# A change to a kernel

A Trainium2 kernel in Tile. Each change is traced through the code before it is run; then its result is given, and at the end why.

## The inputs

From the reference program:

~~~python
D_MODEL = 1024
BATCH = 1
SEQ = 256
DEPTH = 1
HEAD_DIM = 64
MIX_WIDTH = D_MODEL
ATTN_HEADS = 6
ATTN_KV_HEADS = 2
ATTN_GROUP = ATTN_HEADS // ATTN_KV_HEADS
ATTN_WIDTH = ATTN_HEADS * HEAD_DIM
ATTN_KV_WIDTH = ATTN_KV_HEADS * HEAD_DIM
WINDOW = 128
BLOCK_Q = 128
N_BUCKETS = 32
MAX_EXACT = N_BUCKETS // 2
MAX_DISTANCE = WINDOW
RWKV_HEADS = 6
RWKV_HEAD_DIM = 64
RWKV_WIDTH = RWKV_HEADS * RWKV_HEAD_DIM
D_DECAY_LORA = 32
D_AAA_LORA = 32
D_MV_LORA = 16
D_GATE_LORA = 64
RWKV_SHIFT_COLS = 3 * RWKV_WIDTH + D_DECAY_LORA + D_AAA_LORA + D_GATE_LORA
MEM_TOKENS = 256
MEM_HEADS = 4
MEM_WIDTH = MIX_WIDTH - ATTN_WIDTH - RWKV_WIDTH
IN_BASE = ATTN_WIDTH + 2 * ATTN_KV_WIDTH + RWKV_SHIFT_COLS + MEM_WIDTH
D_FF = 2816
CONV_WIDTH = 3
EPS = 1e-6
GN_EPS = 64e-5
L2_EPS = 1e-12
MOBA_HEADS = 8
MOBA_HEAD_DIM = 64
MOBA_BLOCK = 256
MOBA_TOPK = 3
MOBA_Q_CHUNK = 64
DIFF_HEADS = 4
DIFF_HEAD_DIM = 64
ATTN_Q_BLOCK = 128
ROPE_THETA = 10000.0
N_GROUPS = 4
EXPERT_TOPK = 2
def setup_inputs(seed=0):
    out = dict(first_inputs(seed))
    for name, value in second_inputs(seed + 1).items():
        if name != "x":
            out[name + "_2"] = value
    return out
def setup_inputs(seed=0):
    import zlib
    import numpy as np
    out = dict(_drawn_inputs(seed))
    spreads = {}
    factors = {'attn_q_norm': 3.748,
     'attn_k_norm': 3.945,
     'attn_sinks': 8.0,
     'rwkv_w2': 2.744,
     'rwkv_k_k': 3.917,
     'rwkv_ln_b': 7.286,
     'mem_norm_g': 5.857,
     'mem_q_norm': 8.0,
     'mem_k_norm': 8.0,
     'conv_b': 3.394,
     'b_ada_2': 3.362,
     'norm1_g_2': 8.0,
     'lambda_q1_2': 8.0,
     'lambda_k1_2': 8.0,
     'lambda_q2_2': 3.106,
     'lambda_k2_2': 7.409,
     'diff_subln_g_2': 8.0,
     'norm2_g_2': 7.447,
     'b_group_2': 8.0,
     'b_expert_2': 22.271,
     'final_g_2': 8.266}
    for name, (base, spread) in spreads.items():
        noise = np.random.default_rng([zlib.crc32(name.encode()), seed]).standard_normal(out[name].shape)
        drawn = base * np.exp(spread * noise) if base else spread * noise
        out[name] = jnp.asarray(drawn.astype(out[name].dtype))
    for name, factor in factors.items():
        out[name] = (out[name] * factor).astype(out[name].dtype)
    return out
~~~

## The kernel

This version passes the check below. Parts that the changes do not touch are left out, as marked.

~~~python
import math
from contextlib import ExitStack
import numpy as np
import concourse.bass as bass
import concourse.tile as tile
from concourse import mybir
F32 = mybir.dt.float32
F32R = mybir.dt.float32r
BF = mybir.dt.bfloat16
I32 = mybir.dt.int32
U32 = mybir.dt.uint32
AF = mybir.ActivationFunctionType
OP = mybir.AluOpType
AX = mybir.AxisListType
PS = bass.MemoryType.PSUM
T = 256
D = 1024
NE = 32
CAP = 32
EG = 4
OC = 64
NMORE = 9
NRAW = 6
# ... lines 24 to 31 stand in the diff
SEQ = "PMMMPMMMPMMDGMMDGDDGDDDBGBD"
SQ = 1
E4 = 3
EA = 1
E1 = ()
E2 = 0
E3 = 1
FB = 22
LAM_INIT = 0.8 - 0.6 * math.exp(-0.3 * 0)
HEADS = [0, 2, 4, 1, 3, 5]
def _layout(parts):
    at, n = {}, 0
    for name, w in parts:
        at[name] = (n, n + w)
        n += w
    return at, n
MPAR, NMPAR = _layout([("relb", 6), ("w2", 384), ("lw", 384)])
PAR, NPAR = _layout([
    ("mix_g", 8), ("mem_g", 8), ("ffn_g", 8), ("n1_g", 8), ("mu", 10), ("a0", 3), ("k_k", 3), ("k_a", 3),
    ("r_k", 3), ("ln_w", 3), ("ln_b", 3), ("subln", 1), ("gq", 1), ("gk", 1), ("mgq", 1), ("mgk", 1),
    ("c", 8), ("sinks", 6), ("b_rt", 40), ("conv_b", 44), ("conv_w", 132), ("lam", 256),
])
MCST, NMCST = _layout([("tri", 256), ("gmask", 512), ("lev", 384), ("sel", 2), ("hot", 383)])
# ... lines 55 to 59 left out
def consts_of_shapes():
    a, am = np.zeros((128, NCST), np.float32), np.zeros((128, NMCST), np.float32)
    def put(name, v):
        z, (lo, hi) = (a, CST[name]) if name in CST else (am, MCST[name])
        v = np.asarray(v, np.float32)
        z[:v.shape[0], lo:hi] = v.reshape(v.shape[0], hi - lo)
# ... lines 66 to 110 left out
def pack_params(p):
    a, am = np.zeros((128, NPAR), np.float32), np.zeros((128, NMPAR), np.float32)
    def put(name, v, rows=128):
        z, (lo, hi) = (a, PAR[name]) if name in PAR else (am, MPAR[name])
        z[:rows, lo:hi] = np.asarray(v).reshape(rows, hi - lo)
    def cols(v):
        return np.asarray(v).reshape(-1, 128).T
    put("mix_g", cols(p["mix_norm_g"]))
    put("mem_g", cols(p["mem_norm_g"]))
    put("ffn_g", cols(p["ffn_norm_g"]))
    put("n1_g", cols(p["norm1_g_2"]))
    put("mu", cols(p["rwkv_mu"]))
    put("a0", cols(p["rwkv_a0"]))
    put("k_k", cols(p["rwkv_k_k"]))
    put("k_a", cols(p["rwkv_k_a"]))
    put("r_k", cols(p["rwkv_r_k"]))
    put("ln_w", cols(p["rwkv_ln_w"]))
    put("ln_b", cols(p["rwkv_ln_b"]))
    put("subln", cols(p["diff_subln_g_2"]))
    for name, key in (("gq", "attn_q_norm"), ("gk", "attn_k_norm"), ("mgq", "mem_q_norm"), ("mgk", "mem_k_norm")):
        put(name, np.tile(np.asarray(p[key]).reshape(-1), 2))
    put("c", cols(p["c_2"]))
# ... lines 133 to 135 left out
    put("conv_b", cols(p["conv_b"]))
# ... lines 137 to 139 left out
    lo, hi = MPAR["lw"]
    am[32:64, lo:hi] = np.asarray(p["rwkv_a2"])[0]
    am[64:128, lo:hi] = np.asarray(p["rwkv_g2"])[0]
# ... lines 143 to 146 left out
def body(tc, I, O, dbg=None):
    nc = tc.nc
    dbg = dbg or {}
    with ExitStack() as ctx:
        _body(ctx, tc, nc, I, O, dbg)
def _body(ctx, tc, nc, I, O, dbg):
    V, A, P, SY, G = nc.vector, nc.scalar, nc.tensor, nc.sync, nc.gpsimd
    def pool(stack, name, bufs=1, **kw):
# ... lines 155 to 158 left out
    small = pool(ctx, "small", 3)
# ... lines 160 to 162 left out
    ks, nk = _layout([("cst", NCST), ("par", NPAR), ("row1", D), ("row2", D), ("row0", D),
# ... lines 164 to 169 left out
    x = pool(stx, "xs").tile([128, 2, D], F32, name="x")
    SY.dma_start(cst[:, :128], I["consts"][:, :128])
    for t in range(2):
        SY.dma_start(x[:, t, :], I["x"][0, t * 128:t * 128 + 128, :])
    SY.dma_start(cst[:, 128:], I["consts"][:, 128:])
    SY.dma_start(par, I["pars"])
    hst = ExitStack()
    hip = pool(hst, "his")
    raws = [keep.tile([128, 2048], F32, name=f"raw{i}") for i in range(NRAW)]
    ring = {"raw": list(raws), "hi": [hip.tile([128, 2048], F32R, name=f"hi{i}") for i in range(NHIS)]}
    def slot(k):
        ring[k].append(ring[k].pop(0))
        return ring[k][-1]
    mixc = {}
    def C(name):
        z, (lo, hi) = (cst, CST[name]) if name in CST else (mixc["c"], MCST[name])
        return z[:, lo:hi]
    def R(name, n=None):
        z, (lo, hi) = (par, PAR[name]) if name in PAR else (mixc["p"], MPAR[name])
        return z[:, lo:hi] if n is None else z[:, lo + n:lo + n + 1]
    ident, ones = C("ident"), C("ones")
    turn = {"bank": False, "row": 0, "load": None}
    def row():
        turn["row"] += 1
        return part[f"row{turn['row'] % 3}"]
    def broadcast_row(src, name):
        z = row()
        with tc.issue_after(turn["load"]):
            SY.dma_start(z, src.to_broadcast([128, D]))
        return z
    def dump(name, ap):
        if name in dbg:
            SY.dma_start(dbg[name], ap)
    def pt(name="pt"):
        return psm.tile([128, 512], F32, name=name, tag="ps")
    def at(name="at"):
        return acc.tile([128, 512], F32, name=name, tag="acc")
    def rsqrt(y, v, n, scale=1.0):
        w, u = (small.tile([128, n], F32, name=k, tag=f"{k}{n}") for k in ("rs_w", "rs_u"))
        V.tensor_scalar(y.bitcast(I32), v.bitcast(I32), -0.5, float(0x5f3759df), op0=OP.mult, op1=OP.add)
        V.tensor_tensor(w, y, y, op=OP.mult)
        V.tensor_tensor(w, w, v, op=OP.mult)
        V.scalar_tensor_tensor(w, w, -10.0 / 3, w, op0=OP.add, op1=OP.mult)
        V.scalar_tensor_tensor(u, w, 5.0, y, op0=OP.add, op1=OP.mult)
        V.tensor_tensor(w, u, u, op=OP.mult)
        V.scalar_tensor_tensor(w, w, -0.5 * 0.375 ** 3 * scale, v, op0=OP.mult, op1=OP.mult)
        V.scalar_tensor_tensor(y, w, 1.5 * 0.375 * scale, u, op0=OP.add, op1=OP.mult)
    def squares(ssq, src, n):
        for t in range(2):
            junk = small.tile([128, 512], F32, name="junk", tag="junk", bufs=2)
# ... lines 220 to 224 left out
    def square_sums():
        return small.tile([128, 2, 2], F32, name="ssq", tag="ssq")
    def token_rstd(src, ssq):
# ... lines 228 to 231 left out
        ms = small.tile([128, 2], F32, name="ms", tag="ms")
        V.scalar_tensor_tensor(ms, ssq[:, 0, :], D * 1e-6, ssq[:, 1, :], op0=OP.add, op1=OP.add)
        r = small.tile([128, 2], F32, name="rstd", tag="rstd")
        rsqrt(r, ms, 2, math.sqrt(D))
        return r
    def transposed_split(pl, tmp, src, gain, bias, name, j0=0):
        hi = pl.tile([128, 8, T], F32R, name=name + "h", tag="xTh")
        lo = pl.tile([128, 8, T], F32R, name=name + "l", tag="xTl")
        for jj in range(4):
            p = pt()
# ... lines 242 to 246 left out
            for k in range(2):
                j = 2 * jj + k
                split_scaled(tmp, pv[:, k, :], gain[:, j:j + 1], None if bias is None else bias[:, j:j + 1],
                             hi[:, j, :], lo[:, j, :])
        return chunks(hi), chunks(lo)
    def chunks(z):
        return [z[:, k, :] for k in range(z.shape[1])]
    def split_scaled(pl, src, gain, bias, hi, lo):
        if bias is None:
            A.activation(hi, src, AF.Copy, scale=gain)
            V.scalar_tensor_tensor(lo, src, gain, hi.bitcast(F32), op0=OP.mult, op1=OP.subtract)
        else:
            f = pl.tile([128, T], F32, name="sps", tag="sps", bufs=2)
            A.activation(f, src, AF.Identity, bias=bias, scale=gain)
            V.tensor_copy(hi, f)
            V.tensor_tensor(lo, f, hi.bitcast(F32), op=OP.subtract)
    def norm_xT(pl, src, gain, bias, name, ssq=None):
        with ExitStack() as st:
            tmp = pool(st, "norm_" + name)
            r = token_rstd(src, ssq)
            xn = src if name == "m" else tmp.tile([128, 2, D], F32, name=name + "n", tag="xn")
            for n in range(2):
                f = slice(n * 512, n * 512 + 512)
                turn["xn"] = V.tensor_scalar(xn[:, 0, f], src[:, 0, f], r[:, 0:1], None, op0=OP.mult).ins
                if name in "fi":
                    A.activation(xn[:, 1, f], src[:, 1, f], AF.Copy, scale=r[:, 1:2])
                else:
                    turn["xn"] = V.tensor_scalar(xn[:, 1, f], src[:, 1, f], r[:, 1:2], None, op0=OP.mult).ins
            return transposed_split(pl, tmp, xn, gain, bias, name)
    def hold(later, ins):
        tc.add_manual_dep(later, ins.name, mybir.DependencyInfo(mybir.DependencyClass.Sync, mybir.DependencyReason.DATA),
                          reason="memory is short before")
    def piece(srcs, J, behind=None, rest=(), first=0):
        w = sum(s.shape[-1] for s in srcs)
        out, n = [], max(1, 1024 // w)
        m = 2048 // (n * w) * n
        for i0 in range(first, J, m):
            i1 = min(J, i0 + m)
            rv = slot("raw")[:, :(i1 - i0) * w].rearrange("p (j f) -> p j f", f=w)
            c = 0
            for s in srcs:
                turn["load"] = SY.dma_start(rv[:, :, c:c + s.shape[-1]], s[:, i0:i1, :]).ins
                if behind is not None:
                    hold(turn["load"], behind)
                c += s.shape[-1]
            for j0 in range(i0, i1, n):
                k = min(n, i1 - j0)
                hl = slot("hi")
                hv, lv = (z[:, :k * w].rearrange("p (j f) -> p j f", j=k) for z in (hl[:, :1024], hl[:, 1024:]))
                rh = rv[:, j0 - i0:j0 - i0 + k, :]
                A.activation(hv, rh, AF.Copy)
                (G if j0 in rest else V).tensor_tensor(lv, rh, hv.bitcast(F32), op=OP.subtract)
                out.append((j0, k, hv, lv))
        return out
    def raw_piece(src, J, w):
        out, m = [], 2048 // w
        for i0 in range(0, J, m):
            rv = slot("raw").rearrange("p (j f) -> p j f", f=w)
# ... lines 305 to 307 left out
    def cols(w, a, b):
        return w.rearrange("(j p) n -> p j n", p=128)[:, :, a:b]
    def token_major(xs, ws, w, off=0, start=True, stop=True, dst=None):
        dst = dst or [at() for _ in range(2)]
        for i in range(len(ws)):
            for t in range(2):
                tile_major(xs, ws, w, dst, t, i, i + 1, off, start, stop)
        return dst
    def tile_major(xs, ws, w, dst, t, i0, i1, off=0, start=True, stop=True):
        xh, xl = xs
        d, ts = dst[t][:, :w], slice(t * 128, (t + 1) * 128)
# ... lines 319 to 327 left out
    def feature_major(xs, ws, nb, off=0, alloc=None, each=1):
# ... lines 329 to 352 left out
    def heads(ap, d=64):
        return ap.rearrange("p (h d) -> p h d", d=d)
    def pairs(ap):
        return ap.rearrange("p (c h d) -> p c h d", h=2, d=64)
    def half(h):
        return slice(64 * (h % 2), 64 * (h % 2) + 64)
    def bcast(ap, n):
        return ap[:, :, None].to_broadcast([ap.shape[0], ap.shape[1], n])
    mix = ExitStack()
    mp = pool(mix, "mix")
    cat_h, cat_l = [None] * 8, [None] * 8
# ... lines 364 to 370 left out
        V.tensor_tensor(cat_l[ch], src, cat_h[ch].bitcast(F32), op=OP.subtract)
# ... lines 372 to 392 left out
    stage = [kept[:, a:a + 2048] for a in (lo, lo + 2048)] + raws[5:]
    def modulate():
        ca, k = part["ca"], 0
        A.activation(ca, R("c"), AF.Silu)
        for i in range(3):
            p, f = at("ada"), slice(i * 2048, i * 2048 + 2048)
            for j in range(9):
# ... lines 400 to 403 left out
                else:
                    d = G.dma_start(w, w_ada[j * 128:(j + 1) * 128, f]).ins
                    if k <= len(stage):
                        hold(d, turn["sh"])
# ... lines 408 to 410 left out
                if j < 8:
                    yield
            m = small.tile([128, 512], F32, name="ada", tag="junk", bufs=2)
            A.activation(m, p, AF.Copy)
# ... lines 415 to 417 left out
    with tc.issue_after(turn["xn"]):
# ... lines 419 to 421 left out
    for c0, n in ((8, 2), (0, 4), (4, 4)):
        ws = piece([cols(w_in, 640 + c0 * 128, 640 + (c0 + n) * 128)], 8)
        for k, p in enumerate(feature_major(xs, ws, n)):
            ch = c0 + k
            z = A.activation(SH[:, ch, :], p[:, :T], AF.Copy, scale=omu[:, ch:ch + 1]).ins
            if c0 == 0:
                turn["sh"] = z
# ... lines 429 to 431 left out
    for k, nm, n in (("c", "mconsts", NMCST), ("p", "mpars", NMPAR)):
        mixc[k] = mp.tile([128, n], F32, name=nm)
        SY.dma_start(mixc[k], I[nm])
    ws = piece([cols(w_in, 0, 512)], 8)
    for t, p in enumerate(token_major(xs, ws, 512)):
        r = head_rstd(pp, p, 8, "qkr")
        V.tensor_tensor(heads(qn[:, t, :]), heads(p[:, :384]), bcast(r[:, :6], 64), op=OP.mult)
        for dd in range(2):
            V.tensor_tensor(kn[:, t, :, dd, :], heads(p[:, 384:512]), bcast(r[:, 6:8], 64), op=OP.mult)
    ws = piece([cols(w_in, 512, 640), cols(w_in, 1920, 2176)], 8)
    for t, p in enumerate(token_major(xs, ws, 384)):
        A.activation(va[:, t, :], p[:, :128], AF.Copy)
        r = head_rstd(pp, p[:, 128:384], 4, "qmr")
        V.tensor_tensor(heads(qmn[:, t, :]), heads(p[:, 128:384]), bcast(r, 64), op=OP.mult)
    rst = ExitStack()
    rp = pool(rst, "rw")
    tp = pool(rst, "rwt")
    rw = {}
    def rwkv():
        lay, _ = _layout([("XTf", 1536), ("gv", 768), ("VT", 768), ("BT", 768), ("sc", 4), ("ha0", 4), ("oka", 4), ("hka", 4)])
# ... lines 452 to 456 left out
        for t in range(2):
            p = pt()
# ... lines 459 to 462 left out
        with tc.issue_after(turn["xn"]):
# ... lines 464 to 466 left out
        with tc.issue_after(turn["xn"]):
# ... lines 468 to 475 left out
        def head_sums(src):
            p = pt()
# ... lines 478 to 482 left out
        def expand(src12):
            e = tp.tile([128, 2, 384], F32, name="e12", tag="e12", bufs=1)
            for t in range(2):
                A.activation(heads(e[:, t, :]), bcast(src12[:, t * 6:t * 6 + 6], 64), AF.Copy)
            return e
        def spread(e, c):
            p = pt()
# ... lines 490 to 492 left out
        yield
# ... lines 494 to 497 left out
        s12 = small.tile([128, 12], F32, name="s12")
        V.tensor_scalar(s12, head_sums(sq), 1e-24, None, op0=OP.max)
        r12 = small.tile([128, 12], F32, name="r12")
        rsqrt(r12, s12, 12)
        e12 = expand(r12)
        yield
# ... lines 504 to 507 left out
        lo, hi = slice(0, 64), slice(64, 128)
        def lv(n, b=slice(0, 128)):
# ... lines 510 to 512 left out
        def bank():
            turn["bank"] = not turn["bank"]
            return at() if turn["bank"] else pt()
        def quad(p, n):
            return p[:, n * 256:n * 256 + 256].rearrange("p (k s) -> p k s", k=4)
        def mm4(pv, lhs, rhs):
            for k in range(4):
                for b in (lo, hi):
                    turn["mm"] = P.matmul(pv[b, k, :], lhs(b, k), rhs[b, k, :], start=True, stop=True).ins
# ... lines 522 to 524 left out
        def next_x(Z, XX):
            p, z = bank(), xt("X", 2)
            mm4(quad(p, 0), lambda b, k: Z[b, k, :], XX[:, 0])
            mm4(quad(p, 1), lambda b, k: XX[b, 0, k, :], Z)
            A.activation(z, p.rearrange("p (i k s) -> p i k s", i=2, k=4), AF.Copy)
            return z
        Gt = rp.tile([128, 12, 384], F32, name="Gt")
        XTf = spare["XTf"].rearrange("p (u n) -> p u n", u=12)
        AR1 = rp.tile([128, 3, 2, 128], F32, name="AR1")
        VT = spare["VT"].rearrange("p (t n) -> p t n", t=2)
        BT = spare["BT"].rearrange("p (t n) -> p t n", t=2)
        sc = spare["sc"][:, :3]
        st_ = []
        for c in range(3):
            f = slice(c * 128, (c + 1) * 128)
            Pp = tp.tile([128, 2, 2, 128], F32, name="Pp", bufs=2)
            Pi = tp.tile([128, 2, 128], F32, name="Pi", bufs=2)
            p = pt()
# ... lines 543 to 548 left out
            p = pt()
# ... lines 550 to 553 left out
            p = pt()
            P.matmul(p[:, :T], lw[64:128, f], gd[64:128, :], start=True, stop=True)
            A.activation(gv[:, c, :], p[:, :T], AF.Copy)
# ... lines 557 to 578 left out
            A.activation(AR1[:, c], AR[:, 1], AF.Copy)
            yield
            p = pt()
            for t in range(2):
                P.transpose(p[:, t * 128:(t + 1) * 128], vv_[:, c, t * 128:(t + 1) * 128], ident)
            for k, src in enumerate((Bh, Kh)):
                P.transpose(p[:, 256 + k * 128:384 + k * 128], src[:, 0, :], ident)
            pv = p.rearrange("p (t f) -> p t f", t=4)
            A.activation(VT[:, :, f], pv[:, 0:2, :], AF.Copy)
            A.activation(BT[:, :, f], pv[:, 2:4, :], AF.Copy)
            V.reciprocal(sc[:, c:c + 1], Pp[:, 1, 0, 0:1])
            V.tensor_tensor(sc[:, c:c + 1], sc[:, c:c + 1], Pp[:, 0, 1, 127:128], op=OP.mult)
            yield
            LI = tp.tile([128, 4, 128], F32, name="LI", bufs=3)
            for t in range(2):
                ps = [pt() for _ in range(2)]
                for k, src in enumerate((Bh, Kh)):
                    for h in range(2):
                        b = half(h)
                        P.matmul(ps[h][:, k * 256:k * 256 + 256], src[b, t, :], AR[b, t, :, :], start=True, stop=True)
                for h, p in enumerate(ps):
                    k = 2 * h + t
                    V.tensor_tensor(LI[:, k, :], p[:, :128], gm[:, :128], op=OP.mult)
                    V.tensor_tensor(Gt[:, c * 4 + k, :], p[:, 128:], gm[:, 128:], op=OP.mult)
            V.tensor_tensor(LI, LI, ident[:, None, :].to_broadcast([128, 4, 128]), op=OP.add)
            XX = xt("X", 2)
            for b in (lo, hi):
                V.tensor_tensor(XX[b, 0], LI[b, :, b], lv(0, b), op=OP.mult)
            pv = quad(bank(), 0)
            for k in range(4):
                for b in (lo, hi):
                    P.matmul(pv[b, k, :], XX[b, 0, k, :], ident[b, b], start=True, stop=True)
            A.activation(XX[:, 1], pv, AF.Copy)
            st_.append([LI, XX])
            yield
        for n in range(1, 6):
            Z = []
            for LI, XX in st_:
                Z.append(xt("Z")[:, 0])
                V.tensor_tensor(Z[-1], times_x(LI, XX), lv(n), op=OP.mult)
            yield
            for c in range(3):
                st_[c][1] = next_x(Z[c], st_[c][1])
                if n == NEAR and c == 0:
                    rw["near"] = turn["mm"]
            yield
        for c, (LI, XX) in enumerate(st_):
            V.memset(XTf[hi, c * 4:c * 4 + 4, lo], 0.0)
            pv = quad(bank(), 0)
            for k in range(4):
                P.matmul(pv[hi, k, :], LI[lo, k, hi], XX[lo, 1, k, :], start=True, stop=True)
            E = xt("Z")[:, 0]
            V.tensor_copy(E[hi], pv[hi])
            for b in (lo, hi):
                A.activation(XTf[b, c * 4:c * 4 + 4, b], XX[b, 0], AF.Copy)
            pv = quad(bank(), 0)
            for k in range(4):
# ... lines 636 to 641 stand in the diff
        bon = rp.tile([128, 3, T], F32, name="bon")
        for c in range(3):
            V.tensor_tensor(bon[:, c, :], vv_[:, c, :], spread(e12, c), op=OP.mult)
        def unit(hd, t):
            return (hd // 2) * 4 + (hd % 2) * 2 + t
# ... lines 647 to 695 stand in the diff
            v6 = small.tile([128, 6], F32, name="v6")
            V.tensor_reduce(v6, heads(q6), axis=AX.X, op=OP.add)
            V.tensor_scalar(v6, v6, 1.0 / 64, 64e-5, op0=OP.mult, op1=OP.add)
            r6 = small.tile([128, 6], F32, name="r6")
            rsqrt(r6, v6, 6)
            V.tensor_tensor(heads(Yn[:, t, :]), heads(Yn[:, t, :]), bcast(r6, 64), op=OP.mult)
        for c in range(3):
            p = pt()
            for t in range(2):
                P.transpose(p[:, t * 128:(t + 1) * 128], Yn[:, t, c * 128:(c + 1) * 128], ident)
            yb = lp.tile([128, T], F32, name="yb", tag="yb", bufs=2)
            A.activation(yb, p[:, :T], AF.Identity, scale=R("ln_w", c), bias=R("ln_b", c))
            V.tensor_tensor(yb, yb, bon[:, c, :], op=OP.add)
            V.tensor_tensor(yb, yb, gv[:, c, :], op=OP.mult)
            split_to_cat(yb, 3 + c)
    def transpose_to(dst, src, nch, scale=None):
        for c0 in range(0, nch, 2):
            n = min(2, nch - c0)
            p = pt()
            pv = p.rearrange("p (c t) -> p c t", c=2)
            for k in range(n):
                for t in range(2):
                    P.transpose(pv[:, k, t * 128:(t + 1) * 128],
                                src[t][:, (c0 + k) * 128:(c0 + k + 1) * 128], ident)
            A.activation(dst[:, c0:c0 + n, :], pv[:, :n, :], AF.Copy, scale=1.0 if scale is None else scale)
    def scale_rows(S, n, r):
        for h in range(n):
            if h < E2:
                A.activation(S[:, h, :], S[:, h, :], AF.Copy, scale=r[:, h:h + 1])
            else:
                V.tensor_scalar(S[:, h, :], S[:, h, :], r[:, h:h + 1], None, op0=OP.mult)
    def attention():
        bias_line = drams.tile([6, 383], F32, name="bias_line")
        p = pt()
        P.matmul(p[:6, :383], R("relb")[:33, :], C("hot")[:33, :], start=True, stop=True)
        line = pp.tile([6, 383], F32, name="line")
        A.activation(line, p[:6, :383], AF.Copy)
        SY.dma_start(bias_line, line)
        bias = free["bias"].rearrange("p (h k) -> p h k", h=6)
        skew = drams.tile([6, 128 * 384], F32, name="skew")
        SY.dma_start(skew.rearrange("h (q n) -> q h n", n=384)[:, :, :383],
                     bass.AP(tensor=bias_line.tensor, offset=bias_line.offset, ap=[[0, 128], [383, 6], [1, 383]]))
        SY.dma_start(bias, bass.AP(tensor=skew.tensor, offset=skew.offset + 127,
                                   ap=[[383, 128], [128 * 384, 6], [1, 256]]))
        yield
# ... lines 741 to 743 left out
        yield
        transpose_to(qmT, [qmn[:, t, :] for t in range(2)], 2, gqk[:, 1:2])
        transpose_to(mkT, [mkn[:, t, :] for t in range(2)], 2)
        yield
        PT = []
        for t in range(2):
            K = 128 * (t + 1)
            S = free[f"S{t}"].rearrange("p (h k) -> p h k", h=6)
            for h0, n in ((0, 3), (3, 3)) if t == 0 else ((0, 2), (2, 1), (3, 2), (5, 1)):
                p = pt()
                pv = p.rearrange("p (h k) -> p h k", k=K)
                for k in range(n):
                    h = HEADS[h0 + k]
                    P.matmul(pv[:, k, :], qT[half(h), h // 2, t * 128:(t + 1) * 128], kT[half(h), h // 3, :K],
                             start=True, stop=True)
                V.tensor_tensor(S[:, h0:h0 + n, :], pv[:, :n, :], bias[:, h0:h0 + n, 256 - K:], op=OP.add)
            yield
            m = small.tile([128, 6], F32, name="m6")
            V.tensor_reduce(m, S, axis=AX.X, op=OP.max)
            V.tensor_tensor(m, m, R("sinks"), op=OP.max)
            nm = small.tile([128, 6], F32, name="nm6")
            V.tensor_scalar(nm, m, -1.0, None, op0=OP.mult)
            su = small.tile([128, 6], F32, name="su6")
            for h in range(6):
                A.activation(S[:, h, :], S[:, h, :], AF.Exp, bias=nm[:, h:h + 1], accum_out=su[:, h:h + 1])
            sk = small.tile([128, 6], F32, name="sk6")
            V.tensor_tensor(sk, R("sinks"), m, op=OP.subtract)
# ... lines 771 to 774 left out
            yield
# ... lines 776 to 778 left out
            for i0 in range(0, len(blocks), n):
                p = pt()
                pv = p.rearrange("p (b q) -> p b q", q=128)
                for k, (h, kt) in enumerate(blocks[i0:i0 + n]):
                    P.transpose(pv[:, k, :], S[:, h, kt * 128:(kt + 1) * 128], ident)
                d = Pt[i0 // n] if t == 0 else Pt[0][:, i0:i0 + n]
                A.activation(d, pv[:, :n, :], AF.Copy)
            PT += Pt
            yield
        for c in range(3):
            p = at()
            for h in (2 * c, 2 * c + 1):
                b, i = half(h), HEADS.index(h)
                f = slice((h // 3) * 64, (h // 3) * 64 + 64)
# ... lines 793 to 796 left out
            yield
        for c in range(2):
            p2 = at()
            for hh in range(2):
                h = 2 * c + hh
                b = half(h)
                S = free["S1"][:, hh * 512:hh * 512 + 512].rearrange("p (t k) -> p t k", t=2)
                p = pt()
# ... lines 805 to 807 left out
                nm = small.tile([128, 2], F32, name="nm2")
                V.tensor_reduce(nm, pv, axis=AX.X, op=OP.max, negate=True)
                su = small.tile([128, 2], F32, name="su2")
# ... lines 811 to 814 left out
                yield
                Pm = free["PT1"][:, hh * 512:hh * 512 + 512].rearrange("p (t k) -> p t k", t=2)
                p = pt()
# ... lines 818 to 821 left out
                A.activation(Pm, pv, AF.Copy)
                for kt in range(2):
                    P.matmul(p2[b, :T], mv[:, kt, h * 64:h * 64 + 64], Pm[:, kt, :], start=kt == 0, stop=kt == 1)
                yield
            split_to_cat(p2[:, :T], 6 + c)
    rgen = rwkv()
    mgen, agen = modulate(), attention()
    next(agen)
    for _ in range(EA):
        next(rgen)
        next(mgen)
    mem = pp.tile([128, 2, D], F32, name="mem")
    SY.dma_start(mem, I["mem"][0].rearrange("(t p) d -> p t d", p=128))
    ms_ = norm_xT(pp, mem, R("mem_g"), None, "m")
    for _ in range(E4 - EA):
        next(rgen)
        for _ in range(2):
            next(mgen)
    ws = piece([cols(I["w_mem_kv"][0], 0, 512)], 8)
    for t, p in enumerate(token_major(ms_, ws, 512)):
        A.activation(mv[:, t, :], p[:, 256:], AF.Copy)
        r = head_rstd(pp, p[:, :256], 4, "mkr")
        V.tensor_tensor(heads(mkn[:, t, :]), heads(p[:, :256]), bcast(r, 64), op=OP.mult)
        for _ in range(2):
            next(mgen)
    prst.close()
    def turns(*gens):
        gens = [[g, n, 0] for g, n in gens]
        while gens:
            for q in list(gens):
                for _ in range(q[1]):
                    if next(q[0], gens) is gens:
                        gens.remove(q)
# ... lines 855 to 867 stand in the diff
    ast.close()
    mix.close()
    dump("xmix", x)
    if dbg.get("stop") == "mix":
        return
    fst = ExitStack()
    fp = pool(fst, "ffn")
    fx = ExitStack()
    fxp = pool(fx, "ffnx")
    xs = norm_xT(fxp, x, R("ffn_g"), None, "f", ssq)
    act_h = fp.tile([128, FB, T], F32R, name="act_h")
    act_l = fp.tile([128, FB, T], F32R, name="act_l")
    w_up, w_down = I["w_up"][0], I["w_down"][0]
    cw = R("conv_w").rearrange("p (i f) -> p i f", i=3)
    def conv(p, f):
        u = fp.tile([128, T], F32, name="conv", tag="conv", bufs=4)
        A.activation(u, p[:, :T], AF.Identity, scale=cw[:, 2, f:f + 1], bias=R("conv_b", f))
        V.scalar_tensor_tensor(u[:, 1:], p[:, :T - 1], cw[:, 1, f:f + 1], u[:, 1:], op0=OP.mult, op1=OP.add)
        V.scalar_tensor_tensor(u[:, 2:], p[:, :T - 2], cw[:, 0, f:f + 1], u[:, 2:], op0=OP.mult, op1=OP.add)
        return u
    for i in range(FB // 2):
        ws = piece([cols(w_up, 256 * i, 256 * i + 256), cols(w_up, 2816 + 256 * i, 2816 + 256 * i + 256)], 8)
        ps = [p[:, k * T:(k + 1) * T] for p in feature_major(xs, ws, 4, alloc=pt, each=2)
              for k in range(2)]
        for k in range(2):
            f = 2 * i + k
            g, v = conv(ps[k], f), conv(ps[2 + k], FB + f)
            A.activation(g, g, AF.Silu)
            V.tensor_tensor(v, g, v, op=OP.mult)
            A.activation(act_h[:, f, :], v, AF.Copy)
            V.tensor_tensor(act_l[:, f, :], v, act_h[:, f, :].bitcast(F32), op=OP.subtract)
# ... lines 899 to 901 left out
    def mod_row(k, name):
        rows[name] = broadcast_row(ada_d[:, k * D:(k + 1) * D], name)
    def by_j(z):
        return z.rearrange("p (k j) -> p j k", j=8)
    def modulation():
        V.memset(wr[:, :, 4:8], 0.0)
        with tc.issue_after(turn["load"]):
            SY.dma_start(wr[:, :, 0:4], I["w_group_2"][0].rearrange("(j p) e -> p j e", p=128))
            SY.dma_start(wr[:, :, 8:40], I["w_expert_2"][0].rearrange("(j p) e -> p j e", p=128))
            for c, k in ((0, 0), (8, 1), (16, 3)):
                SY.dma_start(m1[:, c:c + 8], ada_d[0, k * D:(k + 1) * D].rearrange("(c p) -> p c", p=128))
        yield
        V.scalar_tensor_tensor(a1, m1[:, 8:16], 1.0, R("n1_g"), op0=OP.add, op1=OP.mult)
        n2 = broadcast_row(I["norm2_g_2"], "n2")
        yield
        mod_row(4, "a2")
        V.scalar_tensor_tensor(rows["a2"], rows["a2"], 1.0, n2, op0=OP.add, op1=OP.mult)
        yield
# ... lines 920 to 922 left out
        V.tensor_reduce(swr, sw.rearrange("p j e -> p e j"), axis=AX.X, op=OP.add)
        p = pt()
        P.matmul(p[:, :40], ones, swr, start=True, stop=True)
        V.tensor_tensor(b_lg, p[:, :40], R("b_rt"), op=OP.add)
        yield
        mod_row(2, "g1")
        yield
        z, sw = row(), fp.tile([128, D], F32, name="shift")
        with tc.issue_after(turn["load"]):
            SY.dma_start(sw, ada_d[:, 3 * D:4 * D].to_broadcast([128, D]))
        yield
        rows["sh2"] = z.rearrange("p (j k) -> p j k", j=8)
        A.activation(rows["sh2"], by_j(sw), AF.Copy)
# ... lines 936 to 940 left out
    for n in range(2):
        dst = None
        for off, J in ((0, 8), (8, 8), (16, 6)):
            ws = piece([w_down[off * 128:(off + J) * 128, n * 512:n * 512 + 512].rearrange("(j p) n -> p j n", p=128)], J)
            dst = token_major((chunks(act_h), chunks(act_l)), ws, 512, off=off, start=off == 0, stop=off == 16, dst=dst)
            next(mod, None)
        for t, p in enumerate(dst):
# ... lines 948 to 960 left out
    with tc.issue_after(turn["xn"]):
        V.tensor_tensor(lj, lq[:, :, 0, :], lq[:, :, 1, :], op=OP.mult)
        V.tensor_reduce(lam[:, 0:2], lj, axis=AX.X, op=OP.add)
        hold(A.activation(lam[:, 0:2], lam[:, 0:2], AF.Exp).ins, turn["mm"])
        V.tensor_tensor(lam[:, 2:3], lam[:, 1:2], lam[:, 0:1], op=OP.subtract)
# ... lines 966 to 971 left out
    w_in2 = I["w_in_2"][0]
# ... lines 973 to 978 left out
    def rope_T(c0, scale, name, tag):
        ws = piece([cols(w_in2, c0, c0 + 512)], 8)
        dst = bp.tile([128, 4, T], F32, name=name, tag=tag, bufs=2)
        ro = []
        for t, p in enumerate(token_major(xs, ws, 512)):
            r1 = bp.tile([128, 512], F32, name="r1", tag="r1", bufs=2)
            r2 = bp.tile([128, 8, 2, 32], F32, name="r2", tag="r2", bufs=2)
            V.tensor_tensor(heads(r1), heads(p), cosb[:, t:t + 1, :].to_broadcast([128, 8, 64]), op=OP.mult)
# ... lines 987 to 994 left out
    def values(c0, name):
        ws = piece([cols(w_in2, c0, c0 + 512)], 8)
        dst = bp.tile([128, 2, 512], F32, name=name, tag="vals", bufs=2)
        for t, p in enumerate(token_major(xs, ws, 512)):
            A.activation(dst[:, t, :], p, AF.Copy)
        return dst
    causal = C("causal")
    def scores(qT, kT, hs, t, su):
        K, n = 128 * (t + 1), len(hs)
        p = pt()
        pv = p.rearrange("p (h k) -> p h k", k=K)
        for k, h in enumerate(hs):
            P.matmul(pv[:, k, :], qT[half(h), h // 2, t * 128:(t + 1) * 128], kT[half(h), h // 2, :K],
# ... lines 1008 to 1010 left out
        nm = small.tile([128, n], F32, name="nm", tag=f"nm{n}")
        V.tensor_reduce(nm, pv[:, :n, :], axis=AX.X, op=OP.max, negate=True)
        S = bp.tile([128, n, K], F32, name="S", tag="S", bufs=4)
# ... lines 1014 to 1016 left out
    def probs_T(dst, S, n, t):
        blocks = [(k, kt) for k in range(n) for kt in range(t + 1)]
        p = pt()
        pv = p.rearrange("p (b q) -> p b q", q=128)
        for i, (k, kt) in enumerate(blocks):
            P.transpose(pv[:, i, :], S[:, k, kt * 128:(kt + 1) * 128], ident)
        A.activation(dst.rearrange("p h k q -> p (h k) q"), pv[:, :len(blocks), :], AF.Copy)
    def moba(qT, kT, vm):
        PT0, PT1 = {}, {}
        for hh in range(2):
            hs = [hh, hh + 2, hh + 4, hh + 6]
            su = small.tile([128, 4], F32, name="su4")
# ... lines 1029 to 1033 left out
            for k, h in enumerate(hs):
                PT0[h] = (d, k)
            yield
            for a in range(2):
                su = small.tile([128, 2], F32, name="su2b")
# ... lines 1039 to 1045 left out
                yield
        for c in range(4):
            p = at()
            for h in (2 * c, 2 * c + 1):
                b, f = half(h), slice(h * 64, h * 64 + 64)
# ... lines 1051 to 1055 left out
            A.activation(o_h[0][:, c, :], p[:, :T], AF.Copy)
            V.tensor_tensor(o_l[0][:, c, :], p[:, :T], o_h[0][:, c, :].bitcast(F32), op=OP.subtract)
            yield
    def proj_d(z):
        z.append(rope_T(1536, 0.125, "qdT", "qT2"))
        yield
        z.append(rope_T(2048, None, "kdT", "kT2"))
        yield
        z.append(values(2560, "vd"))
        yield
    def diff(qT, kT, vd):
        for t in range(2):
            K, n = 128 * (t + 1), 4 // (t + 1)
            po = at()
            for h0 in range(0, 4, n):
                S, sus = [], []
                for comp in range(2):
                    su = small.tile([128, n], F32, name="sud", tag=f"sud{n}")
# ... lines 1074 to 1081 left out
                yield
                d = bp.tile([128, n, t + 1, 128], F32, name="ATd", tag="PT", bufs=7)
                probs_T(d, S[0], n, t)
                for k in range(n):
                    f = slice((h0 + k) * 128, (h0 + k) * 128 + 128)
                    for kt in range(t + 1):
                        P.matmul(po[:, f], d[:, k, kt, :], vd[:, kt, f], start=kt == 0, stop=kt == t)
                yield
            sq = bp.tile([128, 512], F32, name="osq", tag="r1", bufs=2)
            A.activation(sq, po, AF.Square)
            v4 = small.tile([128, 4], F32, name="v4")
            V.tensor_reduce(v4, heads(sq, 128), axis=AX.X, op=OP.add)
            V.tensor_scalar(v4, v4, 1.0 / 128, 1e-6, op0=OP.mult, op1=OP.add)
            r4 = small.tile([128, 4], F32, name="r4")
            rsqrt(r4, v4, 4)
            on = bp.tile([128, 512], F32, name="on", tag="r2", bufs=2)
            V.tensor_tensor(heads(on, 128), heads(po, 128), bcast(r4, 128), op=OP.mult)
            yield
            p = pt()
# ... lines 1101 to 1103 left out
            ts = slice(t * 128, t * 128 + 128)
            A.activation(o_h[1][:, :, ts], pv, AF.Copy, scale=sgain)
            for h in range(4):
                V.scalar_tensor_tensor(o_l[1][:, h, ts], pv[:, h, :], sgain, o_h[1][:, h, ts].bitcast(F32),
                                       op0=OP.mult, op1=OP.subtract)
# ... lines 1109 to 1153 left out
    def logits(n, t):
        p, ts = pt(), slice(t * 128, (t + 1) * 128)
# ... lines 1156 to 1169 left out
    ws = piece([cols(I["w_out_2"][0], 0, 512)], 8)
    for t, p in enumerate(token_major(mhl, ws, 512)):
        added(0, t, p, ssq)
    ws = piece([cols(I["w_out_2"][0], 512, D)], 8)
    ps = [at() for _ in range(2)]
# ... lines 1175 to 1188 left out
    def overflow(op, rk1, val, xa, g2, x):
# ... lines 1190 to 1196 left out
        for rnd in range(-(-(T - CAP) // OC)):
            V.memset(cur, 0.0)
            with tc.For_i(0, NE, 1) as e:
# ... lines 1200 to 1229 left out
                for i, w in enumerate((wg, wu)):
                    raw = raw_piece(lambda a, b: w[bass.ds(e, 1), :, :].rearrange("o (p j) f -> p (o j) f", j=8)[:, a:b, :],
# ... lines 1232 to 1244 left out
                raw = raw_piece(lambda a, b: wd[bass.ds(e, 1), :, :].rearrange("o (p j) d -> p (o j) d", j=4)[:, a:b, :],
# ... lines 1246 to 1289 left out
    V.tensor_reduce(ei, em, axis=AX.X, op=OP.add)
# ... lines 1291 to 1296 left out
    V.scalar_tensor_tensor(e2, over(gi, 2), 8.0, e2, op0=OP.mult, op1=OP.add)
# ... lines 1298 to 1352 left out
        V.tensor_reduce(iv, w4, axis=AX.X, op=OP.add)
        return back, iv
    def load(w, e, k0, n, k, d):
        rv = slot("raw")[:, :n * d].rearrange("p (j f) -> p j f", f=d)
# ... lines 1357 to 1360 left out
        ws = [load(w, EG * g + e, 4 * half, 4, 8, 512) for e in range(EG)]
# ... lines 1362 to 1365 left out
    def hidden(pg, pu):
        h = ep.tile([128, 512], F32, name="h", tag="h", bufs=2)
        A.activation(h, pg, AF.Silu)
        V.tensor_tensor(h, h, pu, op=OP.mult)
        p = pt()
        pv = p.rearrange("p (q s) -> p q s", q=4)
        hv = h.rearrange("p (f q) -> p q f", q=4)
# ... lines 1373 to 1379 left out
        for half in range(2):
# ... lines 1381 to 1423 left out
        V.tensor_tensor(es, es, gw, op=OP.mult)
        V.tensor_tensor(wts, ew, over(es, 2), op=OP.mult)
# ... lines 1426 to 1437 left out
    behind = None
    for g in range(NG):
        pg, pu = at("pg"), at("pu")
# ... lines 1441 to 1455 left out
        behind = g, (pg, pu), home
# ... lines 1457 to 1495 left out
def kernel(**inputs):
# ... lines 1497 to 1500 left out
    I = {n: nc.dram_tensor(f"in_{n}_dram", a.shape, mybir.dt.from_np(a.dtype), kind="ExternalInput").ap()
# ... lines 1502 to 1507 left out
~~~

## The check

Each version is built for the chip and then run in the instruction-level simulator with its race detector on. The run must end, and the outputs must be finite and agree with the reference within bounds. A version can fail by a data race, a semaphore race, a deadlock, NaN or inf, wrong values, a read of memory that it has not written, or a refusal by the build. The simulator fills memory that was never written with NaN and refuses most reads of bytes that still belong to an earlier tile. Tile gives a tile its slot at its first write; tiles of one tag take their slots in the order in which the code first writes them, while other ready work may be reordered; a deadlock over slots is found when the kernel is built.

## Change 1, to the kernel above

~~~diff
--- before.py
+++ after.py
@@ -24,8 +24,9 @@
 NHIS = 4
 NEAR = 3
 RW = 3
-AW = 2
+AW = 3
 MW = 4
+OW = 2
 XTB = 4
 M0 = 1
 GPA = "aa"
@@ -636,6 +637,7 @@
                 P.matmul(pv[lo, k, :], E[hi, k, :], XX[hi, 0, k, :], start=True, stop=True)
             V.tensor_copy(XTf[lo, c * 4:c * 4 + 4, hi], pv[lo])
         yield
+        rw["levels"] = True
         b12 = small.tile([128, 12], F32, name="b12")
         V.tensor_copy(b12, head_sums(rk))
         e12 = expand(b12)
@@ -647,49 +649,51 @@
         cat_chunks(lp, "catr", (3, 4, 5))
         ST = lp.tile([128, 3, 64], F32, name="ST")
         Yn = lp.tile([128, 2, 384], F32, name="Yn")
+        feats = [slice(hd * 64, hd * 64 + 64) for hd in range(6)]
+        def with_v(t, k, stop=False):
+            p = pt()
+            for hd, f in enumerate(feats):
+                P.matmul(p[:, f], Gt[:, unit(hd, t), k * 128:k * 128 + 128], VT[:, t, f], start=hd == 0,
+                         stop=stop and hd == 5)
+            return p
+        def with_state(p, k, stop):
+            for hd, f in enumerate(feats):
+                P.matmul(p[:, f], AR1[half(hd), hd // 2, k, :], ST[half(hd), hd // 2, :], start=False,
+                         stop=stop and hd == 5)
+        pr, py = with_v(0, 1, True), None
         for t in range(2):
             RS = lp.tile([128, 384], F32, name="RS", tag="RS", bufs=2)
             yield
-            for hh in range(2):
-                p = at()
+            if t:
+                with_state(pr, 0, True)
+            V.tensor_copy(RS, pr[:, :384])
+            pu = pt()
+            for hd, f in enumerate(feats):
+                P.matmul(pu[:, f], XTf[:, unit(hd, t), :], RS[:, f], start=True, stop=True)
+            py = with_v(t, 2)
+            yield
+            U = lp.tile([128, 384], F32, name="U", tag="U", bufs=2)
+            V.tensor_copy(U, pu[:, :384])
+            if t == 0:
+                p = pt()
                 for c in range(3):
-                    hd, g = 2 * c + hh, slice(c * 64, c * 64 + 64)
-                    P.matmul(p[:, g], Gt[:, unit(hd, t), 128:256], VT[:, t, hd * 64:hd * 64 + 64],
-                             start=True, stop=t == 0)
-                    if t:
-                        P.matmul(p[:, g], AR1[half(hd), c, 0, :], ST[half(hd), c, :], start=False, stop=True)
-                V.tensor_copy(pairs(RS)[:, :, hh, :], heads(p[:, :192]))
-            p = at()
-            for hd in range(6):
-                f = slice(hd * 64, hd * 64 + 64)
-                P.matmul(p[:, f], XTf[:, unit(hd, t), :], RS[:, f], start=True, stop=True)
-            yield
-            U = lp.tile([128, 384], F32, name="U", tag="U", bufs=2)
-            V.tensor_copy(U, p[:, :384])
-            if t == 0:
-                p = at()
-                for hd in range(6):
-                    f = slice(hd * 64, hd * 64 + 64)
-                    d = p[half(hd), (hd // 2) * 64:(hd // 2) * 64 + 64]
-                    P.matmul(d, BT[:, 0, f], U[:, f], start=True, stop=False)
-                    P.matmul(d, BT[:, 1, f], VT[:, 0, f], start=False, stop=True)
+                    for k in range(2):
+                        for hd in (2 * c, 2 * c + 1):
+                            f = feats[hd]
+                            P.matmul(p[half(hd), c * 64:c * 64 + 64], BT[:, k, f], (VT[:, 0, f] if k else U[:, f]),
+                                     start=k == 0, stop=k == 1)
                 for c in range(3):
                     V.tensor_scalar(ST[:, c, :], p[:, c * 64:(c + 1) * 64], sc[:, c:c + 1], None, op0=OP.mult)
-            yield
-            s6 = small.tile([128, 3, 2], F32, name="s6")
-            yv = pairs(Yn[:, t, :])
-            for hh in range(2):
-                p = at()
-                for c in range(3):
-                    hd, g = 2 * c + hh, slice(c * 64, c * 64 + 64)
-                    u, f = unit(hd, t), slice(hd * 64, hd * 64 + 64)
-                    P.matmul(p[:, g], Gt[:, u, 256:384], VT[:, t, f], start=True, stop=False)
-                    P.matmul(p[:, g], Gt[:, u, 0:128], U[:, f], start=False, stop=t == 0)
-                    if t:
-                        P.matmul(p[:, g], AR1[half(hd), c, 1, :], ST[half(hd), c, :], start=False, stop=True)
-                V.tensor_reduce(s6[:, :, hh], heads(p[:, :192]), axis=AX.X, op=OP.add)
-                V.tensor_scalar(s6[:, :, hh], s6[:, :, hh], 1.0 / 64, None, op0=OP.mult)
-                V.tensor_tensor(yv[:, :, hh, :], heads(p[:, :192]), bcast(s6[:, :, hh], 64), op=OP.subtract)
+                pr = with_v(1, 1)
+            yield
+            if t:
+                with_state(py, 1, False)
+            for hd, f in enumerate(feats):
+                P.matmul(py[:, f], Gt[:, unit(hd, t), 0:128], U[:, f], start=False, stop=hd == 5)
+            s6 = small.tile([128, 6], F32, name="s6")
+            V.tensor_reduce(s6, heads(py[:, :384]), axis=AX.X, op=OP.add)
+            V.tensor_scalar(s6, s6, 1.0 / 64, None, op0=OP.mult)
+            V.tensor_tensor(heads(Yn[:, t, :]), heads(py[:, :384]), bcast(s6, 64), op=OP.subtract)
             yield
             q6 = lp.tile([128, 384], F32, name="q6", tag="q6", bufs=2)
             A.activation(q6, Yn[:, t, :], AF.Square)
@@ -855,13 +859,49 @@
                         break
     lst = ExitStack()
     lp = pool(lst, "rwl")
-    turns((rgen, RW), (agen, AW), (mgen, MW))
-    ring["raw"] = raws[5:] + raws[:5]
+    wo = {}
+    def attended():
+        yield from agen
+        rw["attended"] = True
+    def modulated():
+        yield from mgen
+        rw["modulated"] = True
+    def w_out():
+        while not all(k in rw for k in ("attended", "modulated", "levels")):
+            yield
+        ring["raw"] = raws[5:] + raws[:5]
+        rv = {}
+        for j in (0, 2, 6, 4):
+            z = slot("raw").rearrange("p (j f) -> p j f", f=D)
+            turn["load"] = SY.dma_start(z, cols(I["w_out"][0], 0, D)[:, j:j + 2, :]).ins
+            rv[j], rv[j + 1] = z[:, 0, :], z[:, 1, :]
+        for t in range(2):
+            for n in range(2):
+                wo[t, n] = at()
+        def add(j):
+            hl = slot("hi")
+            hv, lv = hl[:, :1024], hl[:, 1024:]
+            A.activation(hv, rv[j], AF.Copy)
+            V.tensor_tensor(lv, rv[j], hv.bitcast(F32), op=OP.subtract)
+            for t in range(2):
+                ts = slice(t * 128, (t + 1) * 128)
+                for n in range(2):
+                    d, f = wo[t, n], slice(n * 512, n * 512 + 512)
+                    P.matmul(d, cat_h[j][:, ts], hv[:, f], start=j == 0, stop=False)
+                    P.matmul(d, cat_h[j][:, ts], lv[:, f], start=False, stop=False)
+                    P.matmul(d, cat_l[j][:, ts], hv[:, f], start=False, stop=j == 5)
+        wo["add"] = add
+        for j in (0, 1, 2, 6, 7):
+            add(j)
+            yield
+    turns((rgen, RW), (attended(), AW), (modulated(), MW), (w_out(), OW))
+    for j in (3, 4, 5):
+        wo["add"](j)
     ssq = square_sums()
     for n in range(2):
-        ws = piece([cols(I["w_out"][0], n * 512, n * 512 + 512)], 8, behind=rw["near"])
-        for t, p in enumerate(token_major((cat_h, cat_l), [ws[0], ws[3], ws[1], ws[2]], 512)):
-            V.tensor_tensor(x[:, t, n * 512:n * 512 + 512], p, x[:, t, n * 512:n * 512 + 512], op=OP.add)
+        f = slice(n * 512, n * 512 + 512)
+        for t in range(2):
+            V.tensor_tensor(x[:, t, f], wo[t, n], x[:, t, f], op=OP.add)
         squares(ssq, x, n)
     lst.close()
     rst.close()
~~~

### Trace

1. Hunks in order.
- Constants: `AW` 2→3, new `OW = 2`; both only change how `turns` interleaves tracing.
- `rw["levels"] = True`: a Python flag, set after the last `bank()` user.
- RWKV tail: the `at()` tiles are replaced by `pt()` tiles `pr`, `pu`, `py`, `p` (tag "ps"). New helpers `with_v` and `with_state` put all six heads in one tile, columns 0..383. `s6` becomes [128,6].
- `w_out()`: four DMAs into `raw` slots, four `at()` tiles `wo[t,n]` (tag "acc"), `add(j)` with `hi` slots and twelve matmuls; the final adds into `x` read `wo`.

2. `with_v(0, 1, True)`. `Gt[:, u, 128:256]` matches the old operand, and `VT[:, 0, f]` is unchanged. `start=hd == 0` clears the bits of the whole bank on all four quadrants (M=128) and writes columns 0:64. Heads 1..5 write 64:128 … 320:384 without start, onto cleared bits, so they overwrite. The Trainium skill, "PSUM — Partial Sum Buffer", states this idiom holds for groups on disjoint columns. All operands here span 128 partitions. The values equal the old ones.

3. Trip t=0. `RS` copies `pr[:, :384]`. The old `pairs(RS)[:, c, hh, :]` is column c·128+hh·64 = hd·64, so the layout agrees. `pu` uses single start/stop matmuls with K=128. `py = with_v(0, 2)` reads `Gt[..., 256:384]` as before. After the yield, the loop `Gt[:, unit(hd,t), 0:128]` × `U[:, f]` accumulates on set bits, with `stop=hd == 5`. No other start touches `py`'s bank while it is live. `s6` and the mean subtraction cover all six heads.

4. State block `p`, t=0. For c=0 the order is k0 hd0 (partitions 0:64, start), k0 hd1 (64:128, start), k1 hd0, k1 hd1. Does hd1's start clear hd0's bits? It clears only quadrants 2–3, and hd0 lives in quadrants 0–1. For c=1, the starts clear bits of c=0, whose groups are already complete and whose data stays. These are different column tiles with full-K operands `BT[:, k, f]`, writing disjoint partitions. The reorder is sound.

5. Slots of "ps". At the state block `pr` has been read by the `RS` copy and `pu` by the `U` copy. `py` and `p` are live, then the new `pr`. At t=1, `pr` is released by the `RS` copy, and `pu` and the new `py` follow. At most about three tiles are held across yields, and by then `w_out` uses no `pt()`. The `bufs` of `psm` is in left-out lines, so the count cannot be closed; if attention is still running it competes for these slots.

6. Trip t=1, `with_state(pr, 0, True)`, run by hand:
- hd0: `AR1[0:64, 0, 0, :]` × `ST[0:64, 0, :]` → `pr[:, 0:64]`
- hd1: `AR1[64:128, 0, 0, :]` × `ST[64:128, 0, :]` → `pr[:, 64:128]`
- hd2: partitions 0:64, c=1 → `pr[:, 128:192]`
- hd3: partitions 64:128 → `pr[:, 192:256]`
- hd4: partitions 0:64; hd5: partitions 64:128 → `pr[:, 320:384]`

`ST` was written at t=0 for all c on 128 partitions, and `AR1[:, c]` earlier, so the reads are of written bytes. The indices match the old `AR1[half(hd), c, 0, :]`.

7. Do these six matmuls come from one row tile? The Trainium skill, "TensorE: Matmul & The Clock Gate", states that the row position of a tile comes from where `lhsT`/`rhs` start, and that small-K matmuls in distinct row groups run concurrently. K is 64 here, and `half(hd)` alternates the start 0, 64, 0, 64, 0, 64. Consecutive matmuls are therefore in different row tiles. Each has M=128 (`AR1[..., :]` is 128 wide), so each writes all four quadrants of the same tile `pr`, which is one 2 KiB bank.

8. Does anything separate them? They are adjacent in the loop, with no instruction between. `ST` and the `with_v` results were ready before hd0, so no data wait falls between hd0 and hd1. Their columns are disjoint, so there is no address dependency. Tile gives two TensorE instructions queue order only, which does not suffice across row tiles. The PSUM page states that different row tiles may not access one bank at the same time, that software must synchronise them, and that such writes to one bank and quadrant were measured to raise the collision error. The removed code avoided this: `for hh in range(2): p = at()` gave each parity its own tile, so every K=64 matmul into one tile had the same `half(hd)`. The same separation stands in `ps = [pt() for _ in range(2)]` for `LI`, and in `HEADS = [0, 2, 4, 1, 3, 5]` for the scores. `mm4` alternates row tiles but writes `pv[b, ...]`, different quadrants. The new code drops that separation: hd0 and hd1 are an unordered pair on one bank and quadrant.

9. `with_state(py, 1, False)` at t=1 repeats the pattern into `py`, with 64 fp32 columns per matmul. It is a second instance of the same conflict.

10. `w_out` loads. `slot("raw")` after the ring reset gives raws[5], raws[0], raws[1], raws[2] for j = 0, 2, 6, 4. Each is [128, 2, 1024], which is 2048 floats and fits. `rv[0..7]` are all set. raws[5] was a `modulate` stage buffer; tracing waits for "modulated", so the overwrite follows its readers by tile dependency. The dropped `behind=rw["near"]` hold is a Sync edge with the reason "memory is short before". Whether `spare` or `free` alias these raws is in left-out lines.

11. `add(j)`. The order is 0, 1, 2, 6, 7, then 3, 4, 5. `start=j == 0` is on each `wo` tile's first matmul and `stop=j == 5` on its last. Chunks 0–2 and 6–7 come from attention, traced before "attended" is set; 3–5 come after `turns` ends with `rgen` exhausted. `hv` and `lv` are the F32R halves of a `hi` slot, written with the same instructions as in `piece`, and N=512 fits one bank. Products hi·hi, hi·lo and lo·hi pair chunk j with rows j·128 of `w_out`.

12. Slots of "acc". Four `wo` tiles are live until the final adds, where the old code held two at a time. After the three flags no printed `at()` remains in the RWKV tail, so nothing needed by `add(3)` waits on that tag. The build finishes only if `acc` has four slots, and that line is left out.

13. Weighing. Values, indices and accumulation flags close in steps 2–4, 6 and 11. The slot counts in steps 5 and 12 rest on unseen lines and show no fault in the printed ones. The alternating row tiles in `with_state` write one bank with nothing between them, on every schedule, first into `pr` at t=1. The forecast is a PSUM bank conflict reported as a data race.

Verdict before the run: it fails with a data race (chance of passing: 10 in 100).

### Result

The version failed with a data race.

~~~text
PsumBankConflict: PSUM bank conflict (core 0): PE WRITE(pt_2125) and the earlier PE WRITE(pt_2125) both use PSUM bank 6, partitions 0-31, and nothing orders them: the earlier instruction is PE instruction #1196 and engine PE is only synchronized with PE instructions through #1159. PSUM collision: two Tensor Engine matmuls from different row tiles (stationary operands at SBUF partitions 0 and 64, tiling mode 64x128) write the same PSUM bank quadrant (partitions 0-127 and 0-127) without ordering. The PE array runs different row tiles of one tiling mode concurrently; on trn2 this is NRT error 1004 (PSUM_COLLISION) at 4 or more fp32 columns per matmul and silently wrong sums at 1-2 columns.
Prior Instruction I-2188 :  PE Matmult wait:S[DVE_49]>=318 out=[dt.float32@pt_2125_set:[[512, 128], [1, 64]]] in=[dt.float32@ST_2036_set:[[192, 64], [1, 64]], dt.float32@AR1_826_set:[[768, 64], [1, 128]]] start_tensor_calc=False stop_tensor_calc=False tile_size=(64, 128) tile_position=(0, 0) 
Current Instruction I-2189 :  PE Matmult out=[dt.float32@pt_2125_set+64:[[512, 128], [1, 64]]] in=[dt.float32@ST_2036_set+12288:[[192, 64], [1, 64]], dt.float32@AR1_826_set+49152:[[768, 64], [1, 128]]] start_tensor_calc=False stop_tensor_calc=False tile_size=(64, 128) tile_position=(64, 0) 
~~~

## Trying a fix

Steps 7 and 8 found this: `pt_2125` is `pr` at t=1. I-2188 is hd0 at tile position (0, 0), I-2189 is hd1 at (64, 0), columns from 64. Reading both state halves with K=128 removes the row tiles, and mends step 9's `py` too.

~~~diff
--- before.py
+++ after.py
@@ -648,6 +648,7 @@
             return (hd // 2) * 4 + (hd % 2) * 2 + t
         cat_chunks(lp, "catr", (3, 4, 5))
-        ST = lp.tile([128, 3, 64], F32, name="ST")
         Yn = lp.tile([128, 2, 384], F32, name="Yn")
+        ST = Yn[:, 1, :].rearrange("p (c n) -> p c n", n=128)
+        V.memset(ST, 0.0)
         feats = [slice(hd * 64, hd * 64 + 64) for hd in range(6)]
         def with_v(t, k, stop=False):
@@ -658,7 +659,7 @@
             return p
         def with_state(p, k, stop):
-            for hd, f in enumerate(feats):
-                P.matmul(p[:, f], AR1[half(hd), hd // 2, k, :], ST[half(hd), hd // 2, :], start=False,
-                         stop=stop and hd == 5)
+            for c in range(3):
+                P.matmul(p[:, c * 128:(c + 1) * 128], AR1[:, c, k, :], ST[:, c, :], start=False,
+                         stop=stop and c == 2)
         pr, py = with_v(0, 1, True), None
         for t in range(2):
@@ -684,5 +685,8 @@
                                      start=k == 0, stop=k == 1)
                 for c in range(3):
-                    V.tensor_scalar(ST[:, c, :], p[:, c * 64:(c + 1) * 64], sc[:, c:c + 1], None, op0=OP.mult)
+                    for h in range(2):
+                        b = half(h)
+                        V.tensor_scalar(ST[b, c, h * 64:h * 64 + 64], p[b, c * 64:(c + 1) * 64], sc[b, c:c + 1], None,
+                                        op0=OP.mult)
                 pr = with_v(1, 1)
             yield
~~~

Each state matmul now spans 128 partitions with a block-diagonal `ST`, so the other head adds only zeros and every write into `pr` and `py` comes from one row tile. `ST` borrows `Yn[:, 1, :]`, overwritten only after `py` is complete, so no SBUF or PSUM is added. The memset covers the zero blocks. The remaining risk is a later fault in `w_out` or the final adds, hidden by the first; their printed lines show none. Chance of passing: 82 in 100.

The patched version passed the check.

The run confirms the block-diagonal `ST`: the conflict is gone, and no later fault shows in `w_out` or the final adds. The patched version was not run on a chip. The patch cures the fault without a wait between the state matmuls: one K=128 matmul replaces each pair of K=64 ones. Half of each state product is spent on zeros; the change itself stays whole. The `py` half was not tested alone.

## Why change 1 failed

The rule comes from the Trainium skill, "PSUM — Partial Sum Buffer": matmuls from different row tiles of one tiling mode must not write one bank and quadrant without synchronisation. In the kernel before the change, `for hh in range(2): p = at()` gave each parity its own tile, so no such tile took K=64 writes from both row tiles.

A chip should report the error too (not run): these matmuls write 64 fp32 columns, and the page measured error 1004 from 4 columns up.

The trace in hindsight. Steps 7 and 8 decided it and hold. The second instance in step 9, into `py`, was not reported; the patched version does not have it.

Steps 5, 10 and 12 rested on left-out lines. The patched version built and ran, so the "ps" and "acc" slot counts of steps 5 and 12 cause no deadlock. It keeps `w_out` unchanged, so dropping `behind=rw["near"]` (step 10) trips no check in its simulator run.

To carry over. When a change merges several PSUM tiles into one, list the start partition of the operands of every K<128 matmul that now writes it. Different row tiles of one tiling mode writing the same quadrants of one bank need separate tiles, a wait or an explicit drain, even on disjoint columns; a K=128 matmul with zeros in one operand, opposite finite values in the other, can replace the K<128 matmuls and removes the row tiles.
